# A change to a kernel

A Trainium2 kernel in raw Bass. Each change is traced through the code before it is run; then its result is given, and at the end why.

## The inputs

From the reference program:

~~~python
D_MODEL = 1024
BATCH = 1
SEQ = 256
DEPTH = 1
CHUNK = 64
LEFT_CHUNKS = 8
BAND = (LEFT_CHUNKS + 1) * CHUNK
N_HEADS = 8
HEAD_DIM = 64
ATTN_W = N_HEADS * HEAD_DIM
CONV_W = D_MODEL // 2
CONV_K = 3
MAX_REL_PAST = 256
NUM_REL = (CHUNK - 1) + MAX_REL_PAST + 1
PLE_DIM = 256
N_GROUPS = 4
EXPERTS_PER_GROUP = 8
N_EXPERTS = N_GROUPS * EXPERTS_PER_GROUP
TOP_K = 2
D_EXPERT = 512
BLK = 128
EPS = 1e-6
IN_WIDTHS = [ATTN_W, ATTN_W, ATTN_W, CONV_W, CONV_W, CONV_W, D_MODEL, D_MODEL]
IN_TOTAL = sum(IN_WIDTHS)
SPLITS = [int(v) for v in np.cumsum(IN_WIDTHS)[:-1]]
MEM_LEN = 256
NEG_INF = -1e30
BIG = 1e30
GLA_HEADS = 4
GLA_DK = 64
GLA_DV = 128
GLA_RANK = 16
GLA_TAU = 16.0
GLA_CHUNK = 64
NSA_HEADS = 8
NSA_KV_GROUPS = 2
NSA_HPG = NSA_HEADS // NSA_KV_GROUPS
NSA_DH = 64
CMP_BLOCK = 32
CMP_STRIDE = 16
CMP_HIDDEN = 128
SLC_BLOCK = 64
SLC_TOPK = 16
WINDOW = 512
Q_BLOCK = 128
REL_BUCKETS = 32
REL_MAX_DIST = 2048
XA_HEADS = 4
XA_DH = D_MODEL // XA_HEADS
PEER_HEADS = 8
def setup_inputs(seed=0):
    out = dict(first_inputs(seed))
    for name, value in second_inputs(seed + 1).items():
        if name != "x":
            out[name + "_2"] = value
    return out
def setup_inputs(seed=0):
    import zlib
    import numpy as np
    out = dict(_drawn_inputs(seed))
    spreads = {}
    factors = {'g_q': 4.453,
     'g_k': 8.0,
     'b_group': 4.688,
     'b_router': 6.493,
     'g_ple': 6.606,
     'b_ple_gate': 5.897,
     'norm_mix_2': 2.733,
     'gla_gate_b_2': 2.753,
     'gla_out_norm_2': 4.922,
     'cmp_pos_k_2': 8.0,
     'norm_xattn_2': 8.0,
     'norm_mem_2': 8.0,
     'norm_ffn_2': 23.2,
     'norm_final_2': 7.609,
     'cmp_pos_v_2': 2.942}
    for name, (base, spread) in spreads.items():
        noise = np.random.default_rng([zlib.crc32(name.encode()), seed]).standard_normal(out[name].shape)
        drawn = base * np.exp(spread * noise) if base else spread * noise
        out[name] = jnp.asarray(drawn.astype(out[name].dtype))
    for name, factor in factors.items():
        out[name] = (out[name] * factor).astype(out[name].dtype)
    return out
~~~

## The kernel

This version passes the check below. Parts that the changes do not touch are left out, as marked.

~~~python
from contextlib import ExitStack
import numpy as np
import concourse.bass as bass
from concourse import mybir
F32 = mybir.dt.float32
F32R = mybir.dt.float32r
U32 = mybir.dt.uint32
ALU = mybir.AluOpType
ACT = mybir.ActivationFunctionType
X = mybir.AxisListType.X
P = 128
T = 256
TT = T // P
D = 1024
KT = D // P
NEG = -1e30
EPS = 1e-6
HEADS = 8
DH = 64
# ... lines 20 to 27 left out
BATCHES = EXPERTS // BATCH
BUCKETS = 32
TAB = 512
N_CMP = 15
# ... lines 32 to 38 stand in the diff
DEPTH = 3
GROUPS = 8
TOPK = 16
NKEYS = 128
# ... lines 43 to 55 left out
def distance_buckets():
    n = np.arange(T)
    far = 16 + np.floor(np.log(np.maximum(n, 1) / 16.0) / np.log(128.0) * 16).astype(np.int64)
    bucket = np.where(n < 16, n, np.minimum(far, BUCKETS - 1))
# ... lines 60 to 62 left out
class Chain:
    def __init__(self, eng, sem):
        self.eng, self.sem, self.n = eng, sem, 0
    def __call__(self, ins):
        ins.then_inc(self.sem, 1)
# ... lines 68 to 86 left out
def lay_out(inputs):
# ... lines 88 to 91 left out
    for kind, slots in zip(("first", "later"), weight_slots()):
        packed = np.zeros((len(slots), P, SLOT), np.float32)
        for n, pieces in enumerate(slots):
            at = 0
# ... lines 96 to 105 left out
def build(nc, w, buckets, out):
    with ExitStack() as ctx:
        def sb(name, shape, dt=F32):
            return ctx.enter_context(nc.sbuf_tensor(name, shape, dt))
        sems = {}
        def S(name):
            if name not in sems:
                sems[name] = ctx.enter_context(nc.semaphore(name))
            return sems[name]
        bank = [ctx.enter_context(nc.psum_tensor(f"bank{i}", [P, 512], F32)) for i in range(8)]
        table_dram = nc.dram_tensor("distance_table", [HEADS, TAB], F32, kind="Internal")
        ident = sb("ident", [P, P])
        mirror = sb("mirror", [P, P])
        ones = sb("ones", [P, P])
        iota = sb("iota", [P, P])
        vecs = sb("vecs", [P, P])
        eps = sb("eps", [P, 1])
# ... lines 123 to 136 left out
        idx8 = sb("idx8", [P, TT, 16], U32)
        idx8f = sb("idx8f", [P, TT, 16])
        earlier = sb("earlier", [P, P])
        fullest = sb("fullest", [P, 1])
# ... lines 141 to 149 stand in the diff
        cmp_w2 = sb("cmp_w2", [P, 2, DH])
        pos_rows = sb("pos_rows", [SUB, 2, P])
        posT = sb("posT", [P, 2, SUB])
        cmp_h = sb("cmp_h", [P, 2, 2 * N_CMP])
        k_cmpT = sb("k_cmpT", [P, 2 * N_CMP])
        v_cmp = sb("v_cmp", [N_CMP, 2, DH])
        nsa_gate = sb("nsa_gate", [P, TT, 3 * HEADS])
        gla_stat = sb("gla_stat", [P, 3, TT * GLA_HEADS])
# ... lines 158 to 163 left out
        def piece(at, *shape):
            n = int(np.prod(shape))
            assert at + n <= ARENA, (at, shape)
            v = arena[:, at:at + n]
# ... lines 168 to 174 left out
        def scratch(at, *shape):
            return piece(SCR + at, *shape)
# ... lines 177 to 180 left out
        B0 = 3072
# ... lines 182 to 194 left out
        def part(name, at, *shape):
# ... lines 196 to 248 left out
        gqkT = scratch(B0, 4, T)
        gv = scratch(B0 + 1024, TT, 512)
        gr = scratch(B0 + 2048, TT, 512)
        loga = scratch(B0 + 3072, 2, T)
        bcum = scratch(B0 + 3584, 2, T)
        nqT = scratch(B0 + 4096, 4, T)
        kvT = scratch(B0 + 5120, 4, T)
# ... lines 256 to 266 stand in the diff
        bias_c = scratch(B0 + 12288, HEADS, T)
        dist_oh = scratch(B0 + 9728, T)
        dist_row = scratch(B0 + 10240, TAB)
        mem_tok = scratch(B0, TT, D)
# ... lines 271 to 279 left out
        tab_lo = [part(f"tab_lo_{r}", arena_at + 4 * (TABLE + D * r), D) for r in range(PR)]
        DT = TABLE + PR * D
        tab_hi = [part(f"tab_hi_{r}", arena_at + 4 * (DT + D * r), D) for r in range(HI)]
        x_hi = part("x_hi", arena_at + 4 * (DT + HI * D), KT, T)
# ... lines 284 to 288 left out
        e_hi = part("e_hi", arena_at + 4 * HOT, 2, T)
        e_lo = part("e_lo", arena_at + 4 * (HOT + 512), 2, T)
# ... lines 291 to 336 left out
        def phase_end(eng, key):
            phases[key] = phases.get(key, 0) + 1
            eng.drain().then_inc(S("phase"), 1)
            eng.wait_ge(S("phase"), 3 * phases[key])
        def units_block1():
            for qt in range(TT):
                for head in range(HEADS):
                    r, nb = DH * (head % 2), qt + 1
                    q0 = P * qt
                    yield dict(
                        q=[qT[r:r + DH, head // 2, q0:q0 + P]], k=[kT[r:r + DH, head // 2, 0:P * nb]], n=P * nb,
                        bias=[bias1[:, head, q0 - P * b:q0 - P * b + P] for b in range(nb)],
# ... lines 349 to 351 left out
        def units_nsa():
            for qt in range(TT):
                q0 = P * qt
                for head in range(HEADS):
                    r, g, nb = DH * (head % 2), head // 4, qt + 1
                    q = [nqT[r:r + DH, head // 2, q0:q0 + P]]
                    yield dict(
                        q=q, k=[k_cmpT[r:r + DH, N_CMP * g:N_CMP * g + N_CMP]], n=N_CMP,
                        bias=[bias_c[0:N_CMP, head, q0:q0 + P]], v=[[v_cmp[:, g, :]]],
                        gate=nsa_gate[:, qt, 3 * head:3 * head + 1], base=r, start=True, last=False, dest=None)
                    for b3 in range(2):
                        yield dict(
                            q=q, k=[dupT[r:r + DH, 2 * b3 + g, 0:P * nb]], n=P * nb,
                            bias=[bias_sw[:, head, q0 - P * b:q0 - P * b + P] for b in range(nb)],
# ... lines 366 to 434 left out
        def attention_dve(dve, at, units):
# ... lines 436 to 443 left out
            def norm(u):
# ... lines 445 to 450 left out
                if a["gate"] is None:
                    ins = nc.vector.tensor_scalar(probs(u)[:, 0:n], probs(u)[:, 0:n],
                                                  unit[:, 2, u % DEPTH:u % DEPTH + 1], None, ALU.mult)
                else:
                    ins = nc.vector.tensor_scalar(probs(u)[:, 0:n], probs(u)[:, 0:n],
# ... lines 456 to 474 left out
            def copy(u):
                nb, n = (units[u]["n"] + P - 1) // P, min(P, units[u]["n"])
                act.wait_ge(S("att_turns"), u0 + u + 1)
                if u >= 2:
                    act.wait_ge(S("att_values"), u0 + u - 1)
                nc.scalar.copy(att_pt[0:n, u % 2, 0:nb, :].rearrange("p b q -> p (b q)"),
                               bank[2 + u % 2][0:n, 0:P * nb]).then_inc(S("att_turned"), 1)
# ... lines 482 to 541 left out
        def project_tok(pe, tag, wv, kt, c0, cols, t, src, bias=None):
# ... lines 543 to 555 left out
        SPLIT = {"mix": range(0, 10), "mix2": range(LATE_AT + 5, LATE_AT + 9),
                 "mem": range(LATE_AT + 11, LATE_AT + 15),
                 "xa": range(LATE_AT + 15, LATE_AT + 17), "peer": range(LATE_AT + 19, LATE_AT + 21)}
        LAYERS = list(SPLIT)
# ... lines 560 to 577 left out
        def layer_act(act, tag, read, before=None):
# ... lines 579 to 635 left out
        def layer_tok(pe, tag, name, ports, s, bias=None):
# ... lines 637 to 667 left out
        def spread(ap, n):
            return ap.unsqueeze(len(ap.shape)).to_broadcast(list(ap.shape) + [n])
# ... lines 670 to 673 left out
        def _(pe):
# ... lines 675 to 904 left out
            for s in range(2):
                mm = nc.tensor.transpose(bank[6][:, SUB * s:SUB * s + SUB], pos_rows[:, s, :], ident[0:SUB, 0:SUB])
            mm.then_inc(S("pos_turned"), 1)
            pe.wait_ge(S("cmp_in_ready"), 2)
            for s in range(2):
                for i in range(SUB):
                    mm = nc.tensor.matmul(bank[2][:, 32 * s:32 * s + 2 * N_CMP], lhsT=cmp_w1[:, s, i, :],
                                          rhs=cmp_in[:, s, i, :, :].rearrange("p g n -> p (g n)"),
                                          start=i == 0, stop=i == SUB - 1)
            mm.then_inc(S("cmp_hidden"), 1)
            pe.wait_ge(S("cmp_gelu"), 1)
            for half in range(2):
                nc.tensor.matmul(bank[3][DH * half:DH * half + DH, 0:2 * N_CMP], lhsT=cmp_w2[:, 0, :],
                                 rhs=cmp_h[:, 0, :], start=True, stop=True)
            for g in range(2):
                mm = nc.tensor.matmul(bank[7][0:N_CMP, DH * g:DH * g + DH],
                                      lhsT=cmp_h[:, 1, N_CMP * g:N_CMP * g + N_CMP], rhs=cmp_w2[:, 1, :],
# ... lines 922 to 962 stand in the diff
            phase_end(pe, "pe")
            residual_pe(pe, "wout", LATE_AT + 9, catT)
            phase_end(pe, "pe")
# ... lines 966 to 984 left out
            for hh in range(PH):
                wait_nT(pe, "peer", 4)
                mm = nc.tensor.transpose(bank[hh // 4][:, P * (hh % 4):P * (hh % 4) + P],
                                         sk_rows[:, 2 * hh:2 * hh + 2, :].rearrange("p a d -> p (a d)"), ident[:, :])
# ... lines 989 to 993 left out
            for t in range(TT):
                for q in range(4):
                    for x in range(4):
                        hp = 2 * (4 * (q % 2) + x) + q // 2
                        rows = slice(DH * (hp % 2), DH * (hp % 2) + DH)
# ... lines 999 to 1030 left out
            def expert_out(u):
# ... lines 1032 to 1036 left out
                for x, (a, b) in enumerate(((e_hi, tab_hi[n % HI]), (e_lo, tab_hi[n % HI]), (e_hi, tab_lo[n % PR]))):
# ... lines 1038 to 1041 left out
                    for c in range(4):
                        mm = nc.tensor.matmul(bank[c][:, :], lhsT=a[:, u % 2, P * (c // 2):P * (c // 2) + P],
                                              rhs=b[:, 512 * (c % 2):512 * (c % 2) + 512],
                                              start=u == 0 and x == 0, stop=u == NKEYS - 1 and x == 2,
                                              skip_group_check=True)
# ... lines 1047 to 1057 left out
        def _(act):
# ... lines 1059 to 1084 left out
            def read_in1(q):
# ... lines 1086 to 1090 left out
                for m in (2 * q - 12, 2 * q - 11):
                    b = tile_in(act, ("in1", m))
                    dst = convT[:, m, :] if m < 12 else sigT[:, m - 12, :]
                    nc.scalar.activation(dst, b[:, 0:T], ACT.Identity if m < 12 else ACT.Sigmoid,
                                         bias=col("b_in", 12 + m)).then_inc(S("tile_read"), 1)
# ... lines 1096 to 1098 left out
            nc.scalar.activation(qk_stat[:, 1, :], qk_stat[:, 0, :], ACT.Sqrt, bias=eps[:, 0:1],
                                 scale=1.0 / DH).then_inc(S("qk_rms"), 1)
# ... lines 1101 to 1117 left out
            for t in range(TT):
                nc.scalar.activation(route[:, t, 12:16], route[:, t, 12:16], ACT.Exp,
                                     accum_out=route[:, t, 16:17]).then_inc(S("group_exp"), 1)
# ... lines 1121 to 1138 left out
            def rows_hi(e, half):
# ... lines 1140 to 1143 left out
                nc.scalar.activation(out_hi[:, 512 * half:512 * half + 512], bank[2 + half][:, :], ACT.Copy,
                                     scale=row_w[:, 0:1]).then_inc(S("out_hi"), 1)
# ... lines 1146 to 1211 left out
            nc.scalar.copy(pT[:, :, :].rearrange("p k t -> p (k t)"), bank[0][:, :]).then_inc(S("pT_ready"), 1)
# ... lines 1213 to 1218 left out
            act.sem_inc(S("gate_ready"), 1)
# ... lines 1220 to 1231 left out
            def read_front():
                for m in range(4):
                    b = tile_in(act, ("kv", m))
                    nc.scalar.copy(kvT[:, m, :], b[:, 0:T]).then_inc(S("tile_read"), 1)
                for s in range(2):
                    for t in range(TT):
                        b = tile_in(act, ("vsw", s, t))
                        nc.scalar.copy(v_sw[:, s, t, :], b[:, 0:P]).then_inc(S("tile_read"), 1)
# ... lines 1240 to 1243 left out
                nc.scalar.copy(glrT[:, :], b[0:16, 0:T]).then_inc(S("tile_read"), 1)
                act.wait_ge(S("tile_read"), tile_no[("glr", 0)] + 1)
                act.sem_inc(S("glr_ready"), 1)
            def read_in2(q):
                if q < 2:
                    for m in (2 * q, 2 * q + 1):
                        b = tile_in(act, ("gqk", m))
                        nc.scalar.activation(gqkT[:, m, :], b[:, 0:T], ACT.Copy, scale=0.125 if m < 2 else 1.0).then_inc(
                            S("tile_read"), 1)
                if q == 1:
                    for c in range(2):
                        b = tile_in(act, ("loga", c))
                        nc.scalar.activation(loga[:, c, :], b[:, 0:T], ACT.Identity,
                                             bias=col("gla_gate_b_2", c)).then_inc(S("tile_read"), 1)
                if q in (3, 5):
                    s = q // 2 - 1
                    for t in range(TT):
                        b = tile_in(act, ("gvr", s, t))
                        nc.scalar.activation((gv, gr)[s][:, t, :], b[:, :], (ACT.Copy, ACT.Silu)[s]).then_inc(
                            S("tile_read"), 1)
                if q >= 6:
                    for m in (2 * q - 12, 2 * q - 11):
                        b = tile_in(act, ("nq", m))
                        nc.scalar.activation(nqT[:, m, :], b[:, 0:T], ACT.Copy, scale=0.125).then_inc(S("tile_read"), 1)
            layer_act(act, "mix2", read_in2, read_front)
            act.wait_ge(S("tile_read"), tile_no[("loga", 1)] + 1)
            tmp = log_tmp
            chain(nc.scalar.activation(tmp, loga[:, :, :], ACT.Abs))
            chain(nc.scalar.activation(tmp, tmp, ACT.Exp, scale=-1.0))
# ... lines 1273 to 1283 stand in the diff
            act.wait_ge(S("cmp_out"), 1)
# ... lines 1285 to 1308 stand in the diff
                table_dram, T - (CMP_BLOCK - 1) - CMP_STRIDE * (N_CMP - 1), CMP_STRIDE, N_CMP, HEADS, TAB, T)).then_inc(S("bias2_in"), 16)
            attention_act(act, NSA, units_nsa())
            phase_end(act, "act")
            act.dma_start(mem_tok[:, :, :], w["mem_2"][0].rearrange("(t p) d -> p t d", p=P)).then_inc(S("mem_in"), 16)
# ... lines 1313 to 1315 left out
            def read_mem(q):
                if q < 4:
                    for m in (2 * q, 2 * q + 1):
                        b = tile_in(act, ("xk", m))
                        nc.scalar.copy(xkT[:, m, :], b[:, 0:T]).then_inc(S("tile_read"), 1)
                    return
                j = (q - 4) // 2
                for t in range(TT if q % 2 else 0):
                    b = tile_in(act, ("xv", j, t))
                    nc.scalar.copy(xv[:, t, 512 * j:512 * j + 512], b[:, :]).then_inc(S("tile_read"), 1)
# ... lines 1326 to 1328 left out
            def read_xq(q):
                for m in (2 * q, 2 * q + 1):
                    b = tile_in(act, ("xq", m))
                    nc.scalar.activation(xqT[:, m, :], b[:, 0:T], ACT.Copy, scale=1.0 / 16).then_inc(S("tile_read"), 1)
# ... lines 1333 to 1343 left out
            def read_pq(q):
                for m in (2 * q, 2 * q + 1):
                    b = tile_in(act, ("pq", m))
                    nc.scalar.copy(pqT[:, m, :], b[:, 0:T]).then_inc(S("tile_read"), 1)
# ... lines 1348 to 1355 left out
            def table_hi(n):
# ... lines 1357 to 1359 left out
                nc.scalar.copy(tab_hi[n % HI][:, :], tab[n % PR]).then_inc(S("table_hi"), 1)
            def gelu(t):
# ... lines 1362 to 1364 left out
                if done < T:
                    ins = nc.scalar.activation(gtab[:, t, done:T], src[:, done:T], ACT.Gelu_apprx_tanh)
                if done:
                    if times_gated[t] > 2:
                        act.wait_ge(S("tile_gated"), times_gated[t] - 2)
                    ins = nc.scalar.activation(fresh[:, t % 2, 0:done], src[:, 0:done], ACT.Gelu_apprx_tanh)
                ins.then_inc(S("expert_gelu"), 1)
            def scale_hot(g):
                act.wait_ge(S("hot_made"), g + 1)
                for tok in range(4):
                    v = hot[:, g % HOTS, 1, tok, :]
                    ins = nc.scalar.activation(v, v, ACT.Copy, scale=idxT[:, 2, 4 * g + tok:4 * g + tok + 1])
                ins.then_inc(S("hot_ready"), 1)
            def gate_ahead(g):
                act.wait_ge(S("gate_scores"), g + 1)
                t = tile_of[g] + 1
                if t < NKEYS:
                    nc.scalar.copy(gtab[:, t:NKEYS, 4 * g:4 * g + 4], gate_bank(g)[:, t:NKEYS, :]).then_inc(
# ... lines 1383 to 1425 left out
        def _(dve):
# ... lines 1427 to 1525 left out
            def one_hots(g):
                for x in range(2):
                    ins = nc.vector.tensor_tensor(
# ... lines 1529 to 1548 left out
            def rows_lo(e, half):
                dve.wait_ge(S("out_hi"), 2 * e + half + 1)
                cols = slice(512 * half, 512 * half + 512)
                nc.vector.scalar_tensor_tensor(out=out_lo[:, cols], in0=bank[2 + half][:, :], scalar=row_w[:, 0:1],
                                               in1=out_hi[:, cols].bitcast(F32), op0=ALU.mult,
                                               op1=ALU.subtract).then_inc(S("out_lo"), 1)
# ... lines 1555 to 1557 left out
            def hid_lo(e):
                dve.wait_ge(S("hid_hi"), e + 1)
                nc.vector.tensor_tensor(hidP[:, :, 1, :], hid.rearrange("p (f s) -> p f s", f=FT),
                                        hidP[:, :, 0, :].bitcast(F32), ALU.subtract).then_inc(S("hid_lo"), 1)
# ... lines 1562 to 1590 left out
            with dve.Else():
                with dve.Fori(0, EXPERTS // 2) as i:
                    for j in range(2):
# ... lines 1594 to 1598 left out
                        for c in range(4):
# ... lines 1600 to 1602 left out
                            nc.vector.scalar_tensor_tensor(out=hs, in0=bank[4 + c][:, :],
                                                           scalar=gatew[:, t, bass.ds(i * 2 + j, 1)], in1=hs,
                                                           op0=ALU.mult, op1=ALU.add).then_inc(S("moe_added"), 1)
# ... lines 1606 to 1608 left out
            for j in range(2):
                for t in range(TT):
# ... lines 1611 to 1615 left out
                    nc.vector.tensor_tensor(hs, hs, g, ALU.add)
# ... lines 1617 to 1621 left out
            chain(nc.vector.tensor_tensor(loga[:, :, :], loga[:, :, :], log_tmp, ALU.subtract))
            chain(nc.vector.tensor_scalar(loga[:, :, :], loga[:, :, :], 0.5 / 16.0, None, ALU.mult))
            for c in range(2):
                nc.vector.tensor_tensor_scan(bcum[:, c, :], loga[:, c, :], loga[:, c, :], 0.0, ALU.add, ALU.add)
# ... lines 1626 to 1631 stand in the diff
                for g in range(2):
                    for half in range(2):
                        rows = slice(DH * half, DH * half + DH)
                        kv = bank[s][rows, T * g:T * g + T].rearrange("p (n a) -> p a n", a=CMP_STRIDE)
                        for far in range(2):
                            ins = nc.vector.tensor_tensor(
# ... lines 1638 to 1721 stand in the diff
            phase_end(dve, "dve")
            residual_dve(dve, "wout")
            phase_end(dve, "dve")
            dve.wait_ge(S("mem_in"), 16)
# ... lines 1726 to 1750 left out
            def best_sums(n):
                t, hh = n // PH, n % PH
# ... lines 1753 to 1758 left out
            def key_indices(n):
# ... lines 1760 to 1769 left out
                for x in range(2):
                    hh = 2 * g + x
# ... lines 1772 to 1778 left out
            def table_lo(n):
                dve.wait_ge(S("table_hi"), n + 1)
                nc.vector.tensor_tensor(tab_lo[n % PR][:, :], tab[n % PR], tab_hi[n % HI][:, :].bitcast(F32),
                                        ALU.subtract).then_inc(S("table_lo"), 1)
            cvf = cv[:, :, :, :].rearrange("p t a k -> p (t a) k")
            def shift_gates():
                chain(nc.vector.tensor_copy(psum16[:, 1, :], cv[:, :, :, 0].rearrange("p t a -> p (t a)")))
                nc.vector.tensor_tensor(cvf, cvf, spread(psum16[:, 1, :], TOPK), ALU.subtract).then_inc(
                    S("gate_shifted"), 1)
            def norm_gates():
# ... lines 1789 to 1791 left out
                nc.vector.tensor_tensor(fin3[:, 2, :, :].rearrange("p t (a k) -> p (t a) k", k=TOPK), cvf,
                                        spread(psum16[:, 1, :], TOPK), ALU.mult).then_inc(S("peer_top"), 1)
            def make_hot(g):
# ... lines 1795 to 1798 left out
                nc.vector.tensor_tensor(hot[:, g % HOTS, :, :, :],
                                        iota[:, :].unsqueeze(1).unsqueeze(1).to_broadcast([P, 2, 4, P]),
                                        spread(idxT[:, 0:2, 4 * g:4 * g + 4], P), ALU.is_equal).then_inc(S("hot_made"), 1)
# ... lines 1802 to 1814 left out
            def expert_lo(u):
                dve.wait_ge(S("expert_hi"), u + 1)
                nc.vector.tensor_tensor(e_lo[:, u % 2, :], gtab[:, u, :], e_hi[:, u % 2, :].bitcast(F32),
                                        ALU.subtract).then_inc(S("expert_lo"), 1)
# ... lines 1819 to 1848 left out
            for c in range(4):
                hs = h[:, c // 2, 512 * (c % 2):512 * (c % 2) + 512]
                nc.vector.tensor_tensor(hs, hs, bank[c][:, :], ALU.add).then_inc(S("h_final"), 1)
# ... lines 1852 to 1854 left out
            chain(nc.vector.reciprocal(stat[:, 2, :], stat[:, 1, :]))
# ... lines 1856 to 1859 left out
        def _(pool):
            chain = Chain(pool, S("pool_chain"))
            nc.gpsimd.memset(eps[:, :], EPS)
            nc.gpsimd.memset(sel_dup[:, :, :], 0.0)
            nc.gpsimd.memset(modmask[:, :], 0.0)
            nc.gpsimd.memset(ident[:, :], 0.0)
            nc.gpsimd.memset(mirror[:, :], 0.0)
            chain(nc.gpsimd.memset(ones[:, :], 1.0))
            nc.gpsimd.iota(iota[:, :], pattern=[[1, P]], base=0, channel_multiplier=0,
                           allow_small_or_imprecise_dtypes=True)
            nc.gpsimd.affine_select(out=ident[:, :], in_=ident[:, :], compare_op=ALU.not_equal, fill=1.0, base=0,
# ... lines 1871 to 1892 stand in the diff
            def load(n, src):
                if n >= RING:
                    m = n - RING
# ... lines 1896 to 1943 left out
~~~

## The check

Each version is built for the chip and then run in the instruction-level simulator with its race detector on. The run must end, and the outputs must be finite and agree with the reference within bounds. A version can fail by a data race, a semaphore race, a deadlock, NaN or inf, wrong values, a read of memory that it has not written, or a refusal by the build. The simulator fills memory that was never written with NaN and refuses most reads of bytes that still belong to an earlier tile.

## Change 1, to the kernel above

~~~diff
--- before.py
+++ after.py
@@ -32,7 +32,8 @@
 CMP_STRIDE = 16
 CMP_BLOCK = 32
 SUB = 16
-NSUB = T // SUB
+FINE = 4
+LEVELS = (64, 16, 4)
 GLA_HEADS = 4
 XHEADS = 4
 PH = 8
@@ -141,9 +142,10 @@
         overfull = sb("overfull", [P, 1], mybir.dt.int32)
         gatew = sb("gatew", [P, TT, EXPERTS])
         sel_dup = sb("sel_dup", [P, 2, P])
-        modmask = sb("modmask", [P, P + SUB])
-        mask_prev = sb("mask_prev", [P, P])
-        mask_same = sb("mask_same", [P, P])
+        modmask = sb("modmask", [P, P + FINE])
+        mask_mid = sb("mask_mid", [P, P])
+        mask_fine = sb("mask_fine", [P, P])
+        mask_near = sb("mask_near", [P, P])
         w_glr = sb("w_glr", [P, KT, 16])
         glrT = sb("glrT", [16, T])
         gate_w2 = sb("gate_w2", [16, 256])
@@ -256,11 +258,24 @@
         v_sw = scratch(B0 + 6144, 2, TT, P)
         dupT = scratch(B0 + 6656, 4, T)
         catT = scratch(B0 + 7680, KT, T)
-        q_dec = scratch(B0 + 9728, 2, T)
-        gla_a = scratch(B0 + 10240, GLA_HEADS, 2, T)
-        diag = scratch(B0 + 12288, NSUB, SUB, SUB)
-        k_dec = scratch(0, 2, 2, T)
-        o_gla = scratch(1024, TT, 512)
+        q_dec = [scratch(B0 + 9728, 2, T), scratch(18368, 2, T), scratch(18880, 2, T)]
+        k_dec = scratch(0, 2, 3, 2 * T)
+        diag = scratch(B0 + 7680, 2 * T // FINE, FINE, FINE)
+        gla_a = scratch(B0 + 10240, 2, 4, P)
+        gla_far_a = scratch(B0 + 11264, 2, 2, P)
+        gla_tmp = scratch(B0 + 13824, 512)
+        gla_sq = scratch(0, 2, 4, P)
+        o_gla = scratch(B0 + 5120, TT, 512)
+        def decayed_q(v, level):
+            n = LEVELS[level]
+            return v[:, :, n:T].rearrange("p c (u i) -> p c u i", i=n)
+        def decayed_k(v, level, w):
+            n = LEVELS[level]
+            return v.rearrange("p c (a i) -> p c a i", i=4 * n)[:, :, :, 0:w * n]
+        def k_of(level, w):
+            return k_dec[:, level % 2, w - 1, :].rearrange("p (c t) -> p c t", c=2)
+        def band(v, delta):
+            return v.rearrange("p v t j -> p v (t j)")[:, :, FINE * delta:FINE * delta + 5 * (3 - delta) + 1:5]
         cmp_w1 = scratch(B0 + 10240, 2, SUB, P)
         cmp_in = scratch(B0 + 14336, 2, SUB, 2, N_CMP)
         bias_sw = scratch(B0 + 10240, HEADS, T)
@@ -922,41 +937,68 @@
                                       start=True, stop=True)
             mm.then_inc(S("cmp_out"), 1)
             phase_end(pe, "pe")
-            pe.wait_ge(S("q_dec_ready"), 2)
-            for u in range(NSUB):
+            def halves():
                 for c in range(2):
-                    pe.wait_ge(S("k_dec_ready"), 2 * u + c + 1)
                     for r in range(2):
-                        rows = slice(DH * r, DH * r + DH)
-                        for st in range(1 if u < NSUB // 2 else 2):
-                            mm = nc.tensor.matmul(bank[2 * c + r][:, T * st + SUB * u:T * st + SUB * u + SUB],
-                                                  lhsT=k_dec[rows, u % 2, c, P * st:P * st + P],
-                                                  rhs=q_dec[rows, c, SUB * u:SUB * u + SUB], start=True, stop=True)
-                    mm.then_inc(S("k_dec_used"), 1)
-            for n in range(4):
-                c, part = n // 2, n % 2
-                pe.wait_ge(S("diag_ready"), n + 1)
-                for r in range(2):
-                    rows = slice(DH * r, DH * r + DH)
-                    dv = diag[rows, 8 * part:8 * part + 8, :, :].rearrange("p u t j -> p (u t) j")
-                    for j in range(SUB):
-                        mm = nc.tensor.matmul(bank[4 + 2 * c + r][:, P * part:P * part + P], lhsT=modmask[rows, SUB - 1 - j:SUB - 1 - j + P],
-                                              rhs=dv[:, :, j], start=j == 0, stop=j == SUB - 1)
-                mm.then_inc(S("diag_used"), 1)
-            pe.wait_ge(S("gla_a_ready"), 1)
-            for t in range(TT):
-                for hh in range(GLA_HEADS):
-                    for st in range(t + 1):
-                        mm = nc.tensor.matmul(bank[t][:, P * hh:P * hh + P], lhsT=gla_a[:, hh, st, P * t:P * t + P],
-                                              rhs=gv[:, st, P * hh:P * hh + P], start=st == 0, stop=st == t)
-            mm.then_inc(S("gla_out"), 1)
-            pe.wait_ge(S("gla_normed"), 1)
-            for hh in range(GLA_HEADS):
-                for t in range(TT):
-                    at = T * (hh % 2) + P * t
-                    mm = nc.tensor.transpose(bank[2 + hh // 2][:, at:at + P], o_gla[:, t, P * hh:P * hh + P],
-                                             ident[:, :])
-            mm.then_inc(S("gla_turned"), 1)
+                        yield c, r, slice(DH * r, DH * r + DH)
+            def gla_far():
+                pe.wait_ge(S("q_dec_ready"), 1)
+                pe.wait_ge(S("k_dec_ready"), 3)
+                for at, w, st in ((0, 1, 0), (64, 3, 1), (128, 2, 0), (192, 3, 0)):
+                    for c, r, rows in halves():
+                        mm = nc.tensor.matmul(bank[r][:, T * c + at:T * c + at + 64],
+                                              lhsT=k_of(0, w)[rows, c, P * st:P * st + P],
+                                              rhs=q_dec[0][rows, c, 64 * w:64 * w + 64], start=True, stop=True)
+                mm.then_inc(S("gla_level"), 1)
+            def gla_near():
+                pe.wait_ge(S("diag_ready"), 1)
+                for c in range(2):
+                    for j in range(FINE):
+                        for r in range(2):
+                            rows = slice(DH * r, DH * r + DH)
+                            dv = diag[rows, 64 * c:64 * c + 64, :, :].rearrange("p v t j -> p (v t) j")
+                            mm = nc.tensor.matmul(bank[6 + r][:, T * c:T * c + T],
+                                                  lhsT=modmask[rows, FINE - 1 - j:FINE - 1 - j + P],
+                                                  rhs=dv[:, :, j], start=j == 0, stop=j == FINE - 1)
+                mm.then_inc(S("gla_level"), 1)
+            def gla_blocks(level):
+                n = LEVELS[level]
+                pe.wait_ge(S("q_dec_ready"), level + 1)
+                pe.wait_ge(S("k_dec_ready"), 3 * level + 3)
+                def part_w(v, w):
+                    return v.rearrange("p (x w i) -> p x w i", w=4, i=n)[:, :, w, :]
+                for w in range(1, 4):
+                    for t in range(TT):
+                        for c, r, rows in halves():
+                            at = T * c + P * t
+                            mm = nc.tensor.matmul(part_w(bank[2 * level + r][:, at:at + P], w),
+                                                  lhsT=k_of(level, w)[rows, c, P * t:P * t + P],
+                                                  rhs=part_w(q_dec[level][rows, c, P * t:P * t + P], w), start=True,
+                                                  stop=True)
+                mm.then_inc(S("gla_level"), 1)
+            gla_far()
+            gla_near()
+            gla_blocks(1)
+            gla_blocks(2)
+            pe.wait_ge(S("gla_far_copied"), 2)
+            for r in range(2):
+                pe.wait_ge(S("gla_a_ready"), r + 1)
+                for c in range(2):
+                    dv = slice(P * (2 * c + r), P * (2 * c + r) + P)
+                    nc.tensor.matmul(bank[6 + r][:, P * c:P * c + P], lhsT=gla_a[:, r, 2 * c, :],
+                                     rhs=gv[:, 0, dv], start=True, stop=True)
+                    nc.tensor.matmul(bank[6 + r][:, T + P * c:T + P * c + P], lhsT=gla_far_a[:, r, c, :],
+                                     rhs=gv[:, 0, dv], start=True, stop=False)
+                    mm = nc.tensor.matmul(bank[6 + r][:, T + P * c:T + P * c + P], lhsT=gla_a[:, r, 2 * c + 1, :],
+                                          rhs=gv[:, 1, dv], start=False, stop=True)
+                mm.then_inc(S("gla_out"), 1)
+            for r in range(2):
+                pe.wait_ge(S("gla_normed"), r + 1)
+                for c in range(2):
+                    for t in range(TT):
+                        mm = nc.tensor.transpose(bank[2 + r][:, T * c + P * t:T * c + P * t + P],
+                                                 o_gla[:, t, P * (2 * c + r):P * (2 * c + r) + P], ident[:, :])
+                mm.then_inc(S("gla_turned"), 1)
             phase_end(pe, "pe")
             pe.wait_ge(S("bias2_in"), 32)
             attention_pe(pe, NSA, units_nsa())
@@ -1273,11 +1315,27 @@
             nc.scalar.activation(tmp, tmp, ACT.Ln, bias=1.0).then_inc(S("log_part"), 1)
             act.wait_ge(S("cmp_w1_in"), 32)
             phase_end(act, "act")
+            def q_exp(level):
+                act.wait_ge(S("q_diff"), level + 1)
+                v = q_dec[level][:, :, LEVELS[level]:T]
+                nc.scalar.activation(v, v, ACT.Exp).then_inc(S("q_exp"), 1)
+            def k_exp(level):
+                for w in range(1, 4):
+                    act.wait_ge(S("k_diff"), 3 * level + w)
+                    v = decayed_k(k_of(level, w), level, w)
+                    nc.scalar.activation(v, v, ACT.Exp).then_inc(S("k_exp"), 1)
+            q_exp(0)
             act.wait_ge(S("pos_turned"), 1)
             nc.scalar.copy(posT[:, :, :].rearrange("p s i -> p (s i)"), bank[6][:, 0:2 * SUB]).then_inc(S("pos_ready"), 1)
+            k_exp(0)
             act.wait_ge(S("dup_done"), 4)
             for s in range(2):
                 nc.scalar.copy(dupT[:, 2 * s:2 * s + 2, :].rearrange("p g t -> p (g t)"), bank[4 + s][:, :])
+            act.wait_ge(S("diag_diff"), 1)
+            nc.scalar.activation(diag[:, :, :, :], diag[:, :, :, :], ACT.Exp).then_inc(S("diag_exp"), 1)
+            q_exp(1)
+            k_exp(1)
+            q_exp(2)
             act.wait_ge(S("cmp_hidden"), 1)
             nc.scalar.activation(cmp_h[:, :, :], bank[2][:, 0:64].rearrange("p (s n) -> p s n", s=2)[:, :, 0:2 * N_CMP],
                                  ACT.Gelu_apprx_tanh).then_inc(S("cmp_gelu"), 1)
@@ -1285,24 +1343,19 @@
             nc.scalar.copy(k_cmpT[:, :], bank[3][:, 0:2 * N_CMP])
             nc.scalar.copy(v_cmp[:, :, :].rearrange("n g d -> n (g d)"), bank[7][0:N_CMP, 0:P])
             phase_end(act, "act")
-            for c in range(2):
-                act.wait_ge(S("q_diff"), c + 1)
-                nc.scalar.activation(q_dec[:, c, :], q_dec[:, c, :], ACT.Exp).then_inc(S("q_exp"), 1)
-            for u in range(NSUB):
-                for c in range(2):
-                    act.wait_ge(S("k_diff"), 2 * u + c + 1)
-                    nc.scalar.activation(k_dec[:, u % 2, c, :], k_dec[:, u % 2, c, :], ACT.Exp, scale=-1.0).then_inc(
-                        S("k_exp"), 1)
-            for n in range(4):
-                act.wait_ge(S("diag_diff"), n + 1)
-                d = diag[:, 8 * (n % 2):8 * (n % 2) + 8, :, :]
-                nc.scalar.activation(d, d, ACT.Exp).then_inc(S("diag_exp"), 1)
-            act.wait_ge(S("gla_out"), 1)
-            for t in range(TT):
-                nc.scalar.copy(o_gla[:, t, :], bank[t][:, :]).then_inc(S("o_gla_ready"), 1)
-            act.wait_ge(S("gla_squares"), 1)
-            nc.scalar.activation(gla_stat[:, 1, :], gla_stat[:, 0, :], ACT.Sqrt, bias=eps[:, 0:1],
-                                 scale=1.0 / P).then_inc(S("gla_rms"), 1)
+            k_exp(2)
+            act.wait_ge(S("gla_level"), 1)
+            for r in range(2):
+                nc.scalar.copy(gla_far_a[:, r, :, :], bank[r][:, :].rearrange("p (c t) -> p c t", c=2)[:, :, P:T]).then_inc(
+                    S("gla_far_copied"), 1)
+            for r in range(2):
+                act.wait_ge(S("gla_out"), r + 1)
+                for x in range(4):
+                    ins = nc.scalar.activation(gla_sq[:, r, x, :], bank[6 + r][:, P * x:P * x + P], ACT.Square,
+                                               accum_out=gla_stat[:, 0, 4 * r + x:4 * r + x + 1])
+                chain(ins)
+                nc.scalar.activation(gla_stat[:, 1, 4 * r:4 * r + 4], gla_stat[:, 0, 4 * r:4 * r + 4], ACT.Sqrt,
+                                     bias=eps[:, 0:1], scale=1.0 / P).then_inc(S("gla_rms"), 1)
             phase_end(act, "act")
             act.dma_start(bias_sw[:, :, :], toeplitz(table_dram, T - P + 1, 1, P, HEADS, TAB, T)).then_inc(S("bias2_in"), 16)
             act.dma_start(bias_c[0:N_CMP, :, :], toeplitz(
@@ -1626,6 +1679,46 @@
             cg = nsa_gate[:, 0, :].rearrange("p (a b) -> p a b", b=3)[:, :, 0]
             nc.vector.tensor_scalar(cg, cg, late_row[:, 0:1], None, ALU.mult)
             phase_end(dve, "dve")
+            def q_diff(level):
+                n = LEVELS[level]
+                nc.vector.tensor_tensor(decayed_q(q_dec[level], level), decayed_q(bcum, level),
+                                        spread(bcum[:, :, n - 1:T - n:n], n), ALU.subtract).then_inc(S("q_diff"), 1)
+            def k_diff(level):
+                n = LEVELS[level]
+                for w in range(1, 4):
+                    nc.vector.tensor_tensor(decayed_k(k_of(level, w), level, w),
+                                            spread(bcum[:, :, w * n - 1:T:4 * n], w * n),
+                                            decayed_k(bcum, level, w), ALU.subtract).then_inc(S("k_diff"), 1)
+            def q_product(level):
+                dve.wait_ge(S("q_exp"), level + 1)
+                v = q_dec[level][:, :, LEVELS[level]:T]
+                nc.vector.tensor_tensor(v, v, gqkT[:, 0:2, LEVELS[level]:T], ALU.mult).then_inc(S("q_dec_ready"), 1)
+            def k_product(level):
+                for w in range(1, 4):
+                    dve.wait_ge(S("k_exp"), 3 * level + w)
+                    v = decayed_k(k_of(level, w), level, w)
+                    nc.vector.tensor_tensor(v, v, decayed_k(gqkT[:, 2:4, :], level, w),
+                                            ALU.mult).then_inc(S("k_dec_ready"), 1)
+            def diag_diff():
+                b = bcum.rearrange("p c (v t) -> p (c v) t", t=FINE)
+                for delta in range(1, FINE):
+                    ins = nc.vector.tensor_tensor(band(diag, delta), b[:, :, delta:FINE], b[:, :, 0:FINE - delta],
+                                                  ALU.subtract)
+                ins.then_inc(S("diag_diff"), 1)
+            def diag_products():
+                dve.wait_ge(S("diag_exp"), 1)
+                kv = gqkT[:, 2:4, :].rearrange("p c (v j) -> p (c v) j", j=FINE)
+                qv = gqkT[:, 0:2, :].rearrange("p c t -> p (c t)")
+                chain(nc.vector.tensor_tensor(diag, diag, kv.unsqueeze(2).to_broadcast([P, 2 * T // FINE, FINE, FINE]),
+                                              ALU.mult))
+                flat = diag.rearrange("p v t j -> p (v t) j")
+                nc.vector.tensor_tensor(flat, flat, spread(qv, FINE), ALU.mult).then_inc(S("diag_ready"), 1)
+            chain(nc.vector.memset(k_dec[:, :, :, :], 0.0))
+            q_diff(0)
+            k_diff(0)
+            chain(nc.vector.memset(diag[:, :, :, :], NEG))
+            nc.vector.memset(band(diag, 0), 0.0)
+            diag_diff()
             dve.wait_ge(S("dup_done"), 2)
             dve.wait_ge(S("pos_ready"), 1)
             for s in range(2):
@@ -1638,84 +1731,57 @@
                                 cmp_in[rows, s, 8 * far:8 * far + 8, g, :], kv[:, half::2, far:far + N_CMP],
                                 spread(posT[rows, s, 8 * far:8 * far + 8], N_CMP), ALU.add)
                 ins.then_inc(S("cmp_in_ready"), 1)
+            q_diff(1)
+            k_diff(1)
+            q_diff(2)
+            q_product(0)
+            k_product(0)
+            diag_products()
+            q_product(1)
+            k_product(1)
+            q_product(2)
             phase_end(dve, "dve")
-            for c in range(2):
-                chain(nc.vector.tensor_copy(q_dec[:, c, 0:SUB], bcum[:, c, 0:SUB]))
-                nc.vector.tensor_tensor(q_dec[:, c, SUB:T].rearrange("p (u t) -> p u t", t=SUB),
-                                        bcum[:, c, SUB:T].rearrange("p (u t) -> p u t", t=SUB),
-                                        spread(bcum[:, c, SUB - 1:T - SUB:SUB], SUB), ALU.subtract).then_inc(
-                    S("q_diff"), 1)
-            for c in range(2):
-                dve.wait_ge(S("q_exp"), c + 1)
-                nc.vector.tensor_tensor(q_dec[:, c, :], q_dec[:, c, :], gqkT[:, c, :], ALU.mult).then_inc(
-                    S("q_dec_ready"), 1)
-            def k_diff(u):
-                for c in range(2):
-                    if u >= 2:
-                        dve.wait_ge(S("k_dec_used"), 2 * (u - 2) + c + 1)
-                    before = bcum[:, c, SUB * u - 1:SUB * u] if u else 0.0
-                    nc.vector.tensor_scalar(k_dec[:, u % 2, c, :], bcum[:, c, :], before, 0.0, ALU.subtract,
-                                            ALU.max).then_inc(S("k_diff"), 1)
-            k_diff(0)
-            for u in range(NSUB):
-                if u + 1 < NSUB:
-                    k_diff(u + 1)
-                for c in range(2):
-                    dve.wait_ge(S("k_exp"), 2 * u + c + 1)
-                    nc.vector.tensor_tensor(k_dec[:, u % 2, c, :], k_dec[:, u % 2, c, :], gqkT[:, 2 + c, :],
-                                            ALU.mult).then_inc(S("k_dec_ready"), 1)
-            def diag_views(n):
-                c, part = n // 2, n % 2
-                d = diag[:, 8 * part:8 * part + 8, :, :]
-                def by_key(v):
-                    return v[:, P * part:P * part + P].rearrange("p (u t) -> p u t", t=SUB).unsqueeze(2).to_broadcast(
-                        [P, NSUB // 2, SUB, SUB])
-                def by_query(v):
-                    return spread(v[:, P * part:P * part + P], SUB)
-                return c, d, d.rearrange("p u t j -> p (u t) j"), by_key, by_query
-            def diag_diff(n):
-                c, d, flat, by_key, by_query = diag_views(n)
-                if n >= 2:
-                    dve.wait_ge(S("diag_used"), n - 1)
-                chain(nc.vector.tensor_copy(d, by_key(bcum[:, c, :])))
-                chain(nc.vector.tensor_tensor(flat, by_query(bcum[:, c, :]), flat, ALU.subtract))
-                nc.vector.tensor_scalar(flat, flat, 0.0, None, ALU.min).then_inc(S("diag_diff"), 1)
-            def diag_products(n):
-                c, d, flat, by_key, by_query = diag_views(n)
-                dve.wait_ge(S("diag_exp"), n + 1)
-                chain(nc.vector.tensor_tensor(flat, flat, by_query(gqkT[:, c, :]), ALU.mult))
-                nc.vector.tensor_tensor(d, d, by_key(gqkT[:, 2 + c, :]), ALU.mult).then_inc(S("diag_ready"), 1)
-            diag_diff(0)
-            diag_diff(1)
-            diag_products(0)
-            diag_products(1)
-            for n in (2, 3):
-                diag_diff(n)
-                diag_products(n)
-            dve.wait_ge(S("diag_used"), 4)
-            dve.wait_ge(S("k_dec_used"), 2 * NSUB)
-            for hh in range(GLA_HEADS):
-                far, near = bank[hh], bank[4 + hh]
-                tmp = k_dec[:, 0, 0, 0:P]
-                nc.vector.tensor_copy(gla_a[:, hh, 0, P:T], far[:, P:T])
-                for t in range(TT):
-                    a = gla_a[:, hh, t, P * t:P * t + P]
-                    chain(nc.vector.tensor_tensor(a, far[:, T * t + P * t:T * t + P * t + P], mask_prev[:, :], ALU.mult))
-                    chain(nc.vector.tensor_tensor(tmp, near[:, P * t:P * t + P], mask_same[:, :], ALU.mult))
-                    chain(nc.vector.tensor_tensor(a, a, tmp, ALU.add))
-            dve.sem_inc(S("gla_a_ready"), 1)
-            dve.wait_ge(S("o_gla_ready"), TT)
-            og = o_gla[:, :, :].rearrange("p t (a d) -> p (t a) d", d=P)
-            sq = scratch(0, TT * GLA_HEADS, P)
-            chain(nc.vector.tensor_tensor(sq, og, og, ALU.mult))
-            nc.vector.tensor_reduce(gla_stat[:, 0, :], sq, X, ALU.add).then_inc(S("gla_squares"), 1)
-            dve.wait_ge(S("gla_rms"), 1)
-            chain(nc.vector.reciprocal(gla_stat[:, 2, :], gla_stat[:, 1, :]))
-            chain(nc.vector.tensor_tensor(og, og, spread(gla_stat[:, 2, :], P), ALU.mult))
-            nc.vector.tensor_tensor(o_gla[:, :, :], o_gla[:, :, :], gr[:, :, :], ALU.mult).then_inc(S("gla_normed"), 1)
-            dve.wait_ge(S("gla_turned"), 1)
-            for hh in range(GLA_HEADS):
-                nc.vector.tensor_scalar(catT[:, hh, :], bank[2 + hh // 2][:, T * (hh % 2):T * (hh % 2) + T],
+            dve.wait_ge(S("gla_level"), 1)
+            k_diff(2)
+            k_product(2)
+            def masked(level, r, mask):
+                n = LEVELS[level]
+                x = P // (4 * n)
+                tmp = gla_tmp[:, 0:384].rearrange("p (y x i) -> p y x i", y=4, i=3 * n)
+                chain(nc.vector.tensor_tensor(
+                    tmp, bank[2 * level + r][:, :].rearrange("p (y x i) -> p y x i", y=4, i=4 * n)[:, :, :, n:4 * n],
+                    mask[:, :].rearrange("p (x i) -> p x i", i=4 * n)[:, :, n:4 * n].unsqueeze(1).to_broadcast(
+                        [P, 4, x, 3 * n]), ALU.mult))
+                a = gla_a[:, r, :, :].rearrange("p y (x i) -> p y x i", i=4 * n)[:, :, :, n:4 * n]
+                chain(nc.vector.tensor_tensor(a, a, tmp, ALU.add))
+            dve.wait_ge(S("consts"), 2)
+            dve.wait_ge(S("gla_level"), 2)
+            dve.wait_ge(S("gla_far_copied"), 2)
+            for r in range(2):
+                a = gla_a[:, r, :, :]
+                chain(nc.vector.tensor_tensor(a, bank[6 + r][:, :].rearrange("p (y t) -> p y t", t=P),
+                                              mask_near[:, :].unsqueeze(1).to_broadcast([P, 4, P]), ALU.mult))
+                far = bank[r][:, :].rearrange("p (c x t) -> p c x t", c=2, x=4)[:, :, 0:2, :]
+                a = a.rearrange("p (c x) t -> p c x t", c=2)[:, :, :, 64:P]
+                chain(nc.vector.tensor_tensor(a, a, far, ALU.add))
+            for level, mask in ((1, mask_mid), (2, mask_fine)):
+                dve.wait_ge(S("gla_level"), level + 2)
+                for r in range(2):
+                    masked(level, r, mask)
+                    if level == 2:
+                        dve.sem_inc(S("gla_a_ready"), 1)
+            for r in range(2):
+                dve.wait_ge(S("gla_rms"), r + 1)
+                at = slice(4 * r, 4 * r + 4)
+                chain(nc.vector.reciprocal(gla_stat[:, 2, at], gla_stat[:, 1, at]))
+                og = o_gla[:, :, :].rearrange("p t (c x d) -> p t c x d", c=2, x=2)[:, :, :, r, :]
+                chain(nc.vector.tensor_tensor(og, bank[6 + r][:, :].rearrange("p (t c d) -> p t c d", t=TT, c=2),
+                                              spread(gla_stat[:, 2, at].rearrange("p (t c) -> p t c", c=2), P), ALU.mult))
+                nc.vector.tensor_tensor(og, og, gr[:, :, :].rearrange("p t (c x d) -> p t c x d", c=2, x=2)[:, :, :, r, :],
+                                        ALU.mult).then_inc(S("gla_normed"), 1)
+            for r in range(2):
+                dve.wait_ge(S("gla_turned"), r + 1)
+                nc.vector.tensor_scalar(catT[:, r:GLA_HEADS:2, :], bank[2 + r][:, :].rearrange("p (c t) -> p c t", c=2),
                                         col("gla_out_norm_2", 0), None, ALU.mult)
             phase_end(dve, "dve")
             attention_dve(dve, NSA, units_nsa())
@@ -1871,22 +1937,27 @@
                                     pattern=[[-1, P]], channel_multiplier=1)
             nc.gpsimd.affine_select(out=mirror[:, :], in_=mirror[:, :], compare_op=ALU.not_equal, fill=1.0, base=1 - P,
                                     pattern=[[1, P]], channel_multiplier=1)
-            nc.gpsimd.memset(modmask[:, SUB - 1::SUB], 1.0)
+            nc.gpsimd.memset(modmask[:, FINE - 1::FINE], 1.0)
             for g in range(2):
                 d = sel_dup[:, g, :].rearrange("p (a b) -> p a b", a=2)
                 nc.gpsimd.affine_select(out=d, in_=d, compare_op=ALU.not_equal, fill=1.0, base=-DH * g,
                                         pattern=[[0, 2], [-1, DH]], channel_multiplier=1)
-            nc.gpsimd.affine_select(out=mask_prev[:, :].rearrange("p (u t) -> p u t", t=SUB),
-                                    in_=ones[:, :].rearrange("p (u t) -> p u t", t=SUB), compare_op=ALU.is_gt, fill=0.0,
-                                    base=0, pattern=[[SUB, P // SUB], [0, SUB]], channel_multiplier=-1)
             nc.gpsimd.affine_select(out=earlier[:, :], in_=ones[:, :], compare_op=ALU.is_gt, fill=0.0, base=0,
                                     pattern=[[1, P]], channel_multiplier=-1)
-            chain(nc.gpsimd.affine_select(out=mask_same[:, :], in_=ones[:, :], compare_op=ALU.is_ge, fill=0.0, base=0,
-                                          pattern=[[1, P]], channel_multiplier=-1))
-            nc.gpsimd.tensor_tensor(mask_same[:, :], mask_same[:, :], mask_prev[:, :], ALU.subtract)
             chain(nc.gpsimd.affine_select(out=late_row[:, :], in_=ones[:, 0:1], compare_op=ALU.is_ge, fill=0.0,
                                           base=-(CMP_BLOCK - 1), pattern=[[0, 1]], channel_multiplier=1))
             nc.gpsimd.memset(bias1[0:64, :, 0:64], NEG)
+            pool.drain().then_inc(S("consts"), 1)
+            for m, n in ((mask_mid, LEVELS[1]), (mask_fine, LEVELS[2])):
+                chain(nc.gpsimd.affine_select(out=m[:, :].rearrange("p (u t) -> p u t", t=n),
+                                              in_=ones[:, :].rearrange("p (u t) -> p u t", t=n), compare_op=ALU.is_gt,
+                                              fill=0.0, base=0, pattern=[[n, P // n], [0, n]], channel_multiplier=-1))
+            chain(nc.gpsimd.affine_select(out=mask_near[:, :], in_=ones[:, :], compare_op=ALU.is_ge, fill=0.0, base=0,
+                                          pattern=[[1, P]], channel_multiplier=-1))
+            for m, n in ((mask_mid, 4 * LEVELS[1]), (mask_fine, 4 * LEVELS[2]), (mask_near, FINE)):
+                v = m[:, :].rearrange("p (u t) -> p u t", t=n)
+                nc.gpsimd.affine_select(out=v, in_=v, compare_op=ALU.is_ge, fill=0.0, base=0,
+                                        pattern=[[-n, P // n], [0, n]], channel_multiplier=1)
             pool.drain().then_inc(S("consts"), 1)
         @block.sync
         def _(sp):
~~~

### Trace

1. Hunks in order.
- Constants: NSUB goes; FINE=4 and LEVELS=(64,16,4) arrive.
- SBUF: modmask becomes 132 wide; mask_mid, mask_fine and mask_near replace two masks.
- Arena: q_dec becomes three buffers, k_dec is [2,3,512], diag is 2048 wide; gla_a, gla_far_a, gla_tmp, gla_sq and o_gla are placed anew.
- PE: gla_far on banks 0-1, gla_near on 6-7, gla_blocks on 2-5, then outputs on 6-7 and transposes on 2-3.
- ACT: exponentials move a phase earlier; Square with accum_out is added.
- DVE: differences and products move earlier; masking and norm are rewritten.
- Pool: a second "consts" increment and new masks.

2. Arena places, with B0=3072. k_dec holds 2*3*512=3072 and ends exactly at B0. diag is 10752..12800, q_dec[0] 12800..13312, cmp_w1 13312..17408, cmp_in 17408..18368 (960 elements). The other q_dec buffers are 18368..18880 and 18880..19392. Everything written in the compression phase is therefore clear of cmp_w1, cmp_in, kvT (8192..9216) and dupT (9728..10752). diag covers catT exactly, yet catT is written only after "gla_turned". dist_oh shares 12800 with q_dec[0], and its use lies in left-out lines. dist_row shares cmp_w1's start, and "cmp_w1_in" is awaited before the phase barrier. The upper limit is asserted by `piece`, with ARENA left out. The sb tensors grow by 116 floats, 464 bytes.

3. Later aliases. gla_a 13312..14336, gla_far_a 14336..14848 and gla_tmp 16896..17408 lie in dead cmp_w1 and are first written after the second `phase_end`. o_gla at 8192 covers kvT, read only before that barrier. gla_sq takes 0..1024 of k_dec slot 0. ACT writes it after "gla_out", which PE raises after gla_blocks(2). The Trainium skill's tensor engine page says matmuls start and end in program order, so slot 0 has been read.

4. Is each exponent non-positive? Level 0 q: the references `bcum[:, :, n-1:T-n:n]` are 63, 127, 191 for queries 64..255. bcum falls, so each difference is at most 0. k with w=1 subtracts keys 0..63 from value 63; w=3 uses 191 for 0..191. Level 2, w=2 uses 7, 23, ... for the first 8 of each 16. All are at most 0. diag starts at NEG, and Exp gives 0 there; no overflow arises.

5. Unwritten bytes. `chain(nc.vector.memset(k_dec..., 0.0))` fills both slots before k_diff. q_dec lacks positions below n, and PE reads only w=1..3, hence at least n. gla_far for w=1 reads keys 0..127 with 64..127 zero; w=3, st=1 reads 128..255 with 192..255 zero. No mask is needed there. Level 2 reuses slot 0 with finite level-0 remains at positions beyond w*4 of a group; mask_fine zeroes keys with j>=4u and keys before the query's own group of 16, so they vanish.

6. Mask coverage. First pass of the selects: n*u-j>0. Second: j-4n*u>=0. So mid keeps the same 64 and an earlier 16-block, and fine keeps the same 16 and an earlier 4-block. mask_near keeps t-j>=0 within four. Far covers earlier 64-blocks. For t=100: far 0..63, mid 64..95, fine 96..99, near 100. For t=255: 0..191, 192..239, 240..251, 252..255. No gap or overlap.

7. diag bands: for delta=1, flat indices 4, 9, 14 are (1,0), (2,1), (3,2), and bcum t=1..3 minus j=0..2 matches. delta=3 gives index 12, one element. modmask ones at 3, 7, ...; slice start 3-j gives a one at m congruent to j mod 4. The right key rows receive each j. The band-0 memset has no increment, but it precedes the signalled instruction, and the PSUM page calls the VectorE queue strict FIFO.

8. Deadlock in the compression phase? ACT needs q_diff 1, pos_turned, k_diff 1..3, dup_done 4, diag_diff 1, q_diff 2, k_diff 4..6, q_diff 3, then cmp_hidden. DVE does q_diff 1, k_diff 3 and diag_diff first, and next waits for dup_done 2 and pos_ready. ACT reaches pos_ready after q_exp(0). DVE gives cmp_in, q_diff 2, k_diff 6 and q_diff 3 before any exp wait. No cycle.

9. Next phase. q_dec_ready is 3 and k_dec_ready 6 at entry. PE far raises gla_level to 1; near makes 2, blocks(1) 3. DVE waits for 1, then does k_diff to 9; ACT's k_exp(2) feeds k_product, k_dec_ready reaches 9, and blocks(2) makes 4. DVE waits 3 and 4 by `level + 2`. This closes.

10. PSUM collisions. DVE reads banks 0-1 only after gla_far_copied 2, so it never meets ACT there. It reads 6-7 after level 2, while PE works on 2-5. PE refills bank 6+r after gla_a_ready r+1, following chained DVE work. ACT squares bank 6 while PE fills 7; DVE reads bank 6 after gla_rms 1. Transposes into 2-3 come after gla_normed, beyond all masked reads. r selects both row tile and bank, so different row tiles never share a bank in the same stage.

11. Accumulation. In gla_near c=0 finishes j=0..3 before c=1 starts in the same bank. In the output, the T+P*c pair is adjacent, with no start between its members. The zero-region rule on the PSUM page is not violated.

12. Layouts. Output bank is (t,c,d); statistic index 4r+2t+c; spread uses "(t c)". The og view selects head 2c+r, and catT `r:GLA_HEADS:2` gives r and r+2 for c=0 and 1. Far columns 0:64 and 64:128 go to y=2c and 2c+1 at 64:P. All match. Tensor operands keep at most three free dims.

13. Same-engine dependencies. The changed in-place steps on DVE follow either a chain or a wait for ACT's exponential; ACT's Square results are followed by `chain(ins)` before Sqrt. Pool chains the first selects before refining them; the masks are awaited by `dve.wait_ge(S("consts"), 2)`. The first increment still follows a drain, so earlier waits for 1 keep their meaning.

14. Nothing found fails. The riskiest new access is level 2's rewriting of k_dec slot 0 while PE could read it; `dve.wait_ge(S("gla_level"), 1)` orders it, and mask_fine removes the leftovers. Left-out aliases of the early arena writes remain a small doubt. The forecast is a pass.

Verdict before the run: it passes the check (chance of passing: 84 in 100).

### Result

The version passed the check. It also gave the right result on a Trainium2 chip.

## Why change 1 passed

A near version failed with a data race:

~~~text
PsumBankConflict: PSUM bank conflict (core 0): DVE READ(bank0) and the earlier Activation READ(bank0) both use PSUM bank 0, partitions 0-31, and nothing orders them: the earlier instruction is Activation instruction #729 and engine DVE is only synchronized with Activation instructions through #728.
Prior Instruction I-15683 : ACT TensorCopy wait:S[gla_level]>=1 out=[dt.float32@arena_set+38912:[[47360, 128], [1, 256]]] in=[dt.float32@bank0_set+128:[[512, 128], [256, 2], [1, 128]]]  update:S[gla_far_copied]++1
[cut]
~~~

From that version to this one:

~~~diff
--- before.py
+++ after.py
@@ -953,10 +953,12 @@
             def gla_near():
                 pe.wait_ge(S("diag_ready"), 1)
-                for j in range(FINE):
-                    for c, r, rows in halves():
-                        dv = diag[rows, 64 * c:64 * c + 64, :, :].rearrange("p v t j -> p (v t) j")
-                        mm = nc.tensor.matmul(bank[6 + r][:, T * c:T * c + T],
-                                              lhsT=modmask[rows, FINE - 1 - j:FINE - 1 - j + P],
-                                              rhs=dv[:, :, j], start=j == 0, stop=j == FINE - 1, skip_group_check=True)
+                for c in range(2):
+                    for j in range(FINE):
+                        for r in range(2):
+                            rows = slice(DH * r, DH * r + DH)
+                            dv = diag[rows, 64 * c:64 * c + 64, :, :].rearrange("p v t j -> p (v t) j")
+                            mm = nc.tensor.matmul(bank[6 + r][:, T * c:T * c + T],
+                                                  lhsT=modmask[rows, FINE - 1 - j:FINE - 1 - j + P],
+                                                  rhs=dv[:, :, j], start=j == 0, stop=j == FINE - 1)
                 mm.then_inc(S("gla_level"), 1)
             def gla_blocks(level):
@@ -1755,4 +1757,5 @@
             dve.wait_ge(S("consts"), 2)
             dve.wait_ge(S("gla_level"), 2)
+            dve.wait_ge(S("gla_far_copied"), 2)
             for r in range(2):
                 a = gla_a[:, r, :, :]
~~~

The easiest place to break was PSUM banks 0 and 1, which two engines read after `gla_far`. ACT copies columns `P:T` of each half of `bank[r]` into `gla_far_a` and raises `gla_far_copied`; DVE reads the same banks as `far = bank[r][:, :]...`.

`dve.wait_ge(S("gla_level"), 2)` orders DVE behind PE only. ACT's copies start at `gla_level` 1, so nothing in that wait covers them. The near version lacks `dve.wait_ge(S("gla_far_copied"), 2)`, and its message names exactly this pair: DVE READ of bank 0 against the ACT TensorCopy that updates `gla_far_copied`, both reads. By the code the two reads take disjoint columns; the message reports the conflict by bank and partitions, and the Trainium skill's PSUM page counts reads against reads within one bank and quadrant.

With the wait, both copies are complete before DVE touches bank 0 or 1. The count is exact: two increments, one per `r`.

The near version also interleaved the accumulation groups of `gla_near` over `c` within one bank under `skip_group_check=True`. By the PSUM page a second start clears the first group's bits, so j=0 of `c=0` would be overwritten at j=1 rather than added to. The order `c`, then `j`, then `r` closes each group first. No run shows that fault; the message stops at the bank conflict.

The trace in hindsight. The forecast was right. Step 10 decided it by naming `gla_far_copied` 2 as what keeps DVE from meeting ACT in banks 0-1; step 11 closed the accumulation order. Step 14 ranked `k_dec` slot 0 as riskiest, with `gla_level` 1 as its guard; that ordering is real, but the near run points to banks 0-1. Step 2's count of 116 floats, 464 bytes, holds: `modmask` shrinks from 144 to 132, and three masks of 128 replace two, so growth is 128 - 12 = 116 floats. Step 2 rested on left-out lines for `dist_oh`, `dist_row` and `ARENA`; the pass settles those doubts for the simulator, and the chip gave the right result.

To carry over. When a change lets ACT and DVE both read one PSUM bank and quadrant after a PE matmul, check that the later reader is ordered after the other engine's read as well as after PE, even where the columns are disjoint.
